# A change to a kernel

A Trainium2 kernel in raw Bass. Each change is traced through the code before it is run; then its result is given, and at the end why.

## The inputs

From the reference program:

~~~python
D_MODEL = 1024
BATCH = 1
SEQ = 256
DEPTH = 2
N_META = 16
N_MIXERS = 2
N_A_LAYERS = (DEPTH + 1) // 2
N_B_LAYERS = DEPTH // 2
DA_HEADS = 8
DA_HEAD_DIM = D_MODEL // (2 * DA_HEADS)
DA_V_DIM = 2 * DA_HEAD_DIM
Q_BLOCK = 128
SUBLN_EPS = 1e-5
RW_HEAD_DIM = 64
RW_HEADS = D_MODEL // RW_HEAD_DIM
RW_DECAY_LORA = 64
RW_AAA_LORA = 64
RW_GATE_LORA = 160
RW_N_MIX = 6
RW_LNX_EPS = 64e-5
D_FF = 2816
N_EXPERTS = 8
TOP_K = 2
D_FF_EXPERT = 3584
LN_EPS = 1e-5
DEEPNORM_ALPHA = (2.0 * DEPTH) ** 0.25
DEEPNORM_BETA = (8.0 * DEPTH) ** -0.25
N_EVEN = (DEPTH + 1) // 2
N_ODD = DEPTH // 2
MLA_HEADS = 8
MLA_Q_RANK = 384
MLA_KV_RANK = 256
MLA_NOPE = 64
MLA_ROPE = 32
MLA_V = 64
MLA_QK = MLA_NOPE + MLA_ROPE
RET_HEADS = 8
RET_DK = 64
RET_DV = 64
RET_CHUNK = 128
RET_DECAY_BASE = 5.0
GLA_HEADS = 4
GLA_DK = 128
GLA_DV = 256
GLA_GATE_RANK = 16
GLA_TAU = 16.0
GLA_CHUNK = 64
CONV_W = 3
ROPE_THETA = 10000.0
EPS = 1e-6
EVEN_OUT = MLA_HEADS * MLA_V + RET_HEADS * RET_DV
def setup_inputs(seed=0):
    out = dict(first_inputs(seed))
    for name, value in second_inputs(seed + 1).items():
        if name != "x":
            out[name + "_2"] = value
    return out
def setup_inputs(seed=0):
    import zlib
    import numpy as np
    out = dict(_drawn_inputs(seed))
    spreads = {}
    factors = {'attn_lam_k2': 5.596,
     'attn_subln_g': 2.674,
     'rw_k_k': 3.286,
     'rw_lnx_g': 3.473,
     'rw_lnx_b': 3.015,
     'mla_q_norm_2': 8.0,
     'mla_kv_norm_2': 8.0,
     'mla_q_head_norm_2': 8.0,
     'mla_k_head_norm_2': 8.0,
     'ret_out_norm_2': 18.808,
     'mix_norm_odd_2': 2.926,
     'gla_b_gate_fwd_2': 3.871,
     'gla_b_gate_bwd_2': 3.927,
     'gla_out_norm_2': 19.209,
     'ffn_conv_b_2': 13.97,
     'ffn_norm_2': 8.0}
    for name, (base, spread) in spreads.items():
        noise = np.random.default_rng([zlib.crc32(name.encode()), seed]).standard_normal(out[name].shape)
        drawn = base * np.exp(spread * noise) if base else spread * noise
        out[name] = __import__('jax').numpy.asarray(drawn.astype(out[name].dtype))
    for name, factor in factors.items():
        out[name] = (out[name] * factor).astype(out[name].dtype)
    return out
~~~

## The kernel

This version passes the check below. Parts that the changes do not touch are left out, as marked.

~~~python
import numpy as np
import concourse.bass as bass
from concourse import mybir
from contextlib import ExitStack, nullcontext
D, T0, T1, C = 1024, 272, 256, 56
FF, FE, NE = 2816, 3584, 8
ALPHA = float(4.0 ** 0.25)
LAM_INIT = 0.8 - 0.6 * float(np.exp(0.0))
BW = 3072
RING = 3
SLOTS = 2
PIECE = 1024
# ... lines 13 to 113 left out
        p.append((n, 8, fm(lambda inp, n=n: inp[f"rw_{n}"][0])))
# ... lines 115 to 134 left out
    at, out = 0, {}
    for name, n, _ in items:
# ... lines 137 to 140 left out
    at, n = columns(items)
# ... lines 142 to 146 left out
def consts():
    f = np.float32
    p = np.arange(128)
    e8 = np.arange(8)
    def full(n):
        return lambda _: np.full((128, 128), 1.0 / n, f)
    blk = ((p[:, None] // 64) == (p[None, :] // 64)).astype(f)
    i64, j64 = np.arange(64)[None, :], (p % 64)[:, None]
    c = [("ident", 128, lambda _: np.eye(128, dtype=f)),
         ("o1024", 128, full(1024)), ("o128", 128, full(128)), ("o256", 128, full(256)), ("o384", 128, full(384)),
         ("blk", 128, lambda _: blk), ("blk64", 128, lambda _: blk / f(64)),
         ("gm0", 64, lambda _: (j64 <= i64).astype(f)), ("gm1", 64, lambda _: (j64 > i64).astype(f))]
# ... lines 159 to 164 stand in the diff
def distances():
    q = np.arange(384).reshape(3, 128).T
    negd = -np.abs(q[:, :, None] - np.arange(T0)[None, None, :]).astype(np.float32)
    return [("negd", 3 * T0, lambda _: negd.reshape(128, -1))]
def relatives():
    j2 = np.arange(256).reshape(2, 128).T
    rel = (np.arange(256)[None, None, :] - j2[:, :, None]).astype(np.float32)
    return [("relp", 512, lambda _: np.maximum(rel, 0).reshape(128, -1)),
            ("reln", 512, lambda _: np.maximum(-rel, 0).reshape(128, -1))]
def scan_consts():
    f = np.float32
    s, t = (np.arange(128) % 64)[:, None], np.arange(64)[None, :]
    c = [("gm0", 2 * C, lambda _: np.concatenate([s < t[:, 0:C], s <= t[:, 0:C]], axis=1).astype(f)),
         ("gm1", 2 * C, lambda _: np.concatenate([s > t[:, 0:C], s >= t[:, 0:C]], axis=1).astype(f)),
         ("id2", 64, lambda _: (s == t).astype(f))]
    for lv in range(6):
        def level(a, b, lv=lv):
            return ((a >> (lv + 1)) == (b >> (lv + 1))) & (((a >> lv) & 1) == 0) & (((b >> lv) & 1) == 1)
        c.append((f"lu{lv}", 64, lambda _, level=level: level(s, t).astype(f)))
        c.append((f"ld{lv}", 64, lambda _, level=level: level(t, s).astype(f)))
# ... lines 185 to 188 left out
    for n, a in (("begin0", at0), ("begin1", at1)):
        c.append((n, T0, lambda _, a=a: np.broadcast_to(a[None], (128, T0))))
    c.append(("w2", D, lambda inp: np.reshape(inp["rw_w2"][0], (128, D))))
    c.append(("a2", D, lambda inp: np.reshape(inp["rw_a2"][0], (128, D))))
    return c
def moe_consts():
    p = np.arange(128)
    f = np.float32
    return [("iota", 128, lambda _: np.broadcast_to(p.astype(f)[None], (128, 128))),
            ("lt", 128, lambda _: (p[:, None] < p[None, :]).astype(f)),
# ... lines 199 to 206 stand in the diff
    def __init__(self, sem):
        self.sem, self.n, self.at = sem, 0, {}
    def on(self, *key):
        self.n += 1
        if key:
            assert self.at.setdefault(key, self.n) == self.n, key
        return self.sem, 1
    def mark(self, *key):
        assert self.at.setdefault(key, self.n) == self.n, key
    def now(self):
        return self.sem, self.n
# ... lines 218 to 223 left out
    def wait_ge(self, *events):
        for sem, v in events:
            if v > self.past.get(id(sem), 0):
                self.eng.wait_ge(sem, v)
                self.past[id(sem)] = v
# ... lines 229 to 244 left out
        self.at, self.gone = {}, {}
# ... lines 246 to 248 left out
    def take(self, key, n=1):
        b = self.turn
        if b % n or b + n > 8:
            b = -(-b // n) * n % 8
        self.turn = (b + n) % 8
        free = [ev for k in self.held[b:b + n] if k is not None for ev in self.gone.get(k, ())]
        self.held[b:b + n] = [key] * n
        self.at[key] = b
        return b, free
# ... lines 258 to 260 left out
def split_plan(blocks):
    flat = [(t, bi, x) for bi, (b, _) in enumerate(blocks) for t, x in b]
    high, low, slot, before = {}, {}, {}, {}
    at = {"next": 0, "piece": 0, "low": None, "ahead": True}
    held = [None] * SLOTS
    def low_part(turn):
        if at["low"]:
            low.setdefault(turn, []).append(at["low"])
            at["low"] = None
# ... lines 270 to 309 left out
def build(nc, x_d, ws_d, par_d, con_d, dis_d, scn_d, rel_d, ow_d, moe_d, pos_d, out_d):
    fp32, i32, u32, f32r = mybir.dt.float32, mybir.dt.int32, mybir.dt.uint32, mybir.dt.float32r
    ALU, ACT, AX = mybir.AluOpType, mybir.ActivationFunctionType, mybir.AxisListType
    MUL, ADD, SUB, MAXO = ALU.mult, ALU.add, ALU.subtract, ALU.max
    ctx = ExitStack()
    with ctx:
# ... lines 316 to 322 left out
        par_t, con_t, pos_t = sb("par", [128, np_]), sb("con", [128, nc_]), sb("pos", [128, 8], i32)
        flag_t = sb("flag", [128, 8], i32)[:, 0:1]
        xt = sb("xt", [128, 8 * T0])
        AB = 8 * T0
        XW = AB + 112
        NL = 2 * SLOTS * BW + 4 * XW
# ... lines 329 to 334 left out
        scan_t = sb("scan_t", [128, NL])
# ... lines 336 to 346 left out
        ps_t = ctx.enter_context(nc.psum_tensor("ps", [128, 8, 512], fp32))
        PS = ps_t[:, :, :]
        def par(n):
            return par_t[:, pc[n][0]:pc[n][0] + pc[n][1]]
        def con(n):
            return con_t[:, cc[n][0]:cc[n][0] + cc[n][1]]
        def cut(t, off, *shape):
            n = int(np.prod(shape))
            assert off + n <= t.shape[1], (off, shape, t.shape)
            v = t[:, off:off + n]
            if len(shape) == 2:
                v = v.rearrange("p (a b) -> p a b", a=shape[0])
            if len(shape) == 3:
                v = v.rearrange("p (a b c) -> p a b c", a=shape[0], b=shape[1])
            return v
        def at(off, *shape):
            return cut(arena, off, *shape)
        def bc(v, *shape):
            return v.broadcast_to([v.shape[0], *shape])
        def f32(v):
            return v.bitcast(fp32)
        pe, dv, ac, po = (Signal(sem(f"s_{n}_done")) for n in ("pe", "dve", "act", "pool"))
        s_in = {n: sem(f"s_in_{n}") for n in ("x", "par", "con", "pos", "dis", "scn", "rel", "ow", "moe")}
        IN_X, IN_PAR, IN_CON, IN_POS, IN_DIS, IN_SCN, IN_REL, IN_OW, IN_MOE = (
# ... lines 371 to 376 left out
        psum = Banks()
        every = [pe, dv, ac, po, *few_of, *many_of]
        def bar(*key):
            return [s[key] for s in (pe, dv, ac, po)]
# ... lines 381 to 383 left out
        for n, (t, _, _) in enumerate(flat):
# ... lines 385 to 397 left out
        def split_low(w, e, turn, *free):
            for bi, p in low_at.get(turn, ()):
                if p != 2:
                    c, s = piece_of(bi, p), slot_of[bi]
                    w.wait_ge(ac["high", bi, p], *slot_free(bi), *free)
                    e.tensor_tensor(sl[s][:, c], ring[:, bi % RING, c], f32(sh[s][:, c]), SUB).then_inc(*dv.on("low", bi, p))
        def split_low_pool(w, e, turn, *free):
            for bi, p in low_at.get(turn, ()):
                if p == 2:
                    c, s = piece_of(bi, p), slot_of[bi]
                    w.wait_ge(ac["high", bi, p], *slot_free(bi), *free)
                    e.tensor_tensor(sl[s][:, c], ring[:, bi % RING, c], f32(sh[s][:, c]), SUB).then_inc(*po.on("low", bi, p))
# ... lines 410 to 426 left out
        def high_part(e, x, k, src):
            n = src.shape[1]
            e.activation(x.h[:, k:k + n, :], src, ACT.Copy).then_inc(*ac.on("high", x.name, k))
        def low_part(w, e, x, k, src):
            n = src.shape[1]
            w.wait_ge(ac["high", x.name, k], dv.now())
            e.tensor_tensor(x.l[:, k:k + n, :], src, f32(x.h[:, k:k + n, :]), SUB).then_inc(*dv.on("low", x.name, k))
# ... lines 434 to 470 left out
        def colsum_pe(w, e, key, mat, src, n, T, *begin):
            b, free = psum.take(key)
            w.wait_ge(*free, IN_CON, *begin)
            for k in range(n):
                last = e.matmul(PS[:, b, 0:T], con(mat), src[:, k, :], start=k == 0, stop=k == n - 1)
            last.then_inc(*pe.on(*key))
        def layer_norm_pe(w, e, key, src, tmp, T, *begin):
# ... lines 478 to 480 left out
            for k in range(8):
                w.wait_ge(ac[key, "square", k])
                last = e.matmul(PS[:, b, 0:T], con("o1024"), tmp[:, k, :], start=k == 0, stop=k == 7)
            last.then_inc(*pe.on(key, "var"))
        def layer_norm_dve(w, e, key, src, dst, small, T, g, x):
            b = psum[key, "mean"]
            for k in range(8):
                w.wait_ge(pe[key, "mean"], dv.now())
                e.tensor_tensor(src[:, k, :], src[:, k, :], PS[:, b, 0:T], SUB).then_inc(*dv.on(key, "centred", k))
            psum.gone[key, "mean"] = [dv.now()]
            b = psum[key, "var"]
            w.wait_ge(pe[key, "var"], dv.now())
            e.tensor_scalar(small, PS[:, b, 0:T], 1e-5, None, ADD).then_inc(*dv.on(key, "eps"))
            psum.gone[key, "var"] = [dv.now()]
            w.wait_ge(ac[key, "root"])
            e.reciprocal(small, small).then_inc(*dv.on())
            w.wait_ge(IN_PAR)
            for k in range(8):
                w.wait_ge(dv.now())
                e.scalar_tensor_tensor(out=src[:, k, :], in0=src[:, k, :], scalar=par(g)[:, k:k + 1], in1=small, op0=MUL, op1=MUL).then_inc(
# ... lines 501 to 503 left out
        def layer_norm_act(w, e, key, src, dst, tmp, small, bb, x, *free):
            for k in range(8):
                w.wait_ge(dv[key, "centred", k])
                e.activation(tmp[:, k, :], src[:, k, :], ACT.Square).then_inc(*ac.on(key, "square", k))
            w.wait_ge(dv[key, "eps"])
            e.activation(small, small, ACT.Sqrt).then_inc(*ac.on(key, "root"))
            for k in range(8):
                w.wait_ge(dv[key, "scaled", k])
                e.activation(dst[:, k, :], src[:, k, :], ACT.Identity, bias=par(bb)[:, k:k + 1]).then_inc(*ac.on(key, "out", k))
# ... lines 513 to 515 left out
        def rms_norm_pe(w, e, key, tmp, n, T, mat):
            b, free = psum.take((key, "var"))
            w.wait_ge(*free, IN_CON)
            for k in range(n):
                w.wait_ge(ac[key, "square", k])
# ... lines 521 to 536 left out
            e.tensor_scalar(small, PS[:, b, 0:T], 1e-6, None, ADD).then_inc(*dv.on(key, "eps"))
# ... lines 538 to 547 left out
        def staged(n, stages):
            for step in range(n + stages - 1):
                for j in range(stages - 1, -1, -1):
                    if 0 <= step - j < n:
                        yield j, step - j
# ... lines 553 to 615 left out
        def attention_dve(w, e):
# ... lines 617 to 677 left out
            e.tensor_scalar(lam[:, 6:7], par("subln"), 1.0 - LAM_INIT, None, MUL).then_inc(*dv.on())
            for j, h in staged(8, 4):
                if j == 1:
                    w.wait_ge(pe["sub", h], dv.now())
                    e.tensor_scalar(Qa[:, h, :], PS[:, psum["sub", h], 0:T0], 1e-5, None, ADD).then_inc(*dv.on("sub eps", h))
                    psum.gone["sub", h] = [dv.now()]
                if j == 2:
                    w.wait_ge(ac["sub root", h], dv.now())
                    e.reciprocal(Qa[:, h, :], Qa[:, h, :]).then_inc(*dv.on())
# ... lines 687 to 699 left out
        def attention_act(w, e):
# ... lines 701 to 747 left out
            for j, h in staged(8, 4):
                if j == 0:
                    w.wait_ge(ac["values", h], pe["scores", 23])
                    e.activation(Qa[:, h, :], Oa[:, h, :], ACT.Square).then_inc(*ac.on("sub squares", h))
                if j == 1:
                    w.wait_ge(dv["sub eps", h])
                    e.activation(Qa[:, h, :], Qa[:, h, :], ACT.Sqrt).then_inc(*ac.on("sub root", h))
# ... lines 755 to 775 left out
        def hidden_pool(w, e, H, f, src, ready):
            w.wait_ge(ready, ac["hidden", H.name, f])
            e.tensor_tensor(H.l[:, f, :], src, f32(H.h[:, f, :]), SUB).then_inc(*po.on("hidden", H.name, f))
# ... lines 779 to 788 left out
        def ffn_act(w, e):
            w.wait_ge(*bar("attention"))
            for n, i in enumerate(tiles["ffn_gu"]):
                f, s = n // 2, f_sg[n // 2 % 2]
                split_high(w, e, i)
                if n % 2 == 0:
                    w.wait_ge(pe["ffn_gu", n], *([po["hidden", "ffn", f - 2]] if f > 1 else []))
                    e.activation(s[:, 0, :], PS[:, psum["ffn_gu", n], 0:T0], ACT.Sigmoid).then_inc(*ac.on("ffn sigmoid", f))
# ... lines 797 to 822 left out
        def ffn_pool(w, e):
            w.wait_ge(*bar("attention"))
# ... lines 825 to 832 left out
        Rr, Kr, KK, Vr, Yb = (at(i * AB, 8, T0) for i in range(5))
        DP = Yb
        hid_o = 5 * AB
        HW, HA, HG, HG2 = (at(hid_o + i * T0, T0) for i in range(4))
        tail_o = hid_o + 4 * T0
# ... lines 838 to 852 left out
        def project_dve(w, e):
            w.wait_ge(*bar("ffn"))
            e.tensor_scalar(DP[:, :, 0:1], X[:, :, 0:1], -1.0, None, MUL).then_inc(*dv.on())
            e.tensor_tensor(DP[:, :, 1:T0], X[:, :, 0:T0 - 1], X[:, :, 1:T0], SUB).then_inc(*dv.on())
            def step(m, k):
                if k:
                    low_part(w, e, x_mix[m], k - 1, XS[:, (k - 1) % 4, None, :])
                if k < 8:
                    v = XS[:, k % 4, :]
                    before = ac["high", f"mix{m}", k - 4] if k > 3 else ac["high", f"mix{m - 1}", k + 4] if m else None
                    w.wait_ge(dv.now(), IN_PAR, *([before] if before else []))
                    e.scalar_tensor_tensor(out=v, in0=DP[:, k, :], scalar=par(f"mu0{m}")[:, k:k + 1], in1=X[:, k, :], op0=MUL, op1=ADD).then_inc(*dv.on())
                    w.wait_ge(dv.now(), po["next difference"])
                    e.scalar_tensor_tensor(out=v, in0=DN[:, k, :], scalar=par(f"mu1{m}")[:, k:k + 1], in1=v, op0=MUL, op1=ADD).then_inc(*dv.on("mixed", m, k))
# ... lines 867 to 883 left out
            for j, k in staged(8, 3):
                if j == 0:
                    w.wait_ge(ac["rkv1", 7])
                    e.tensor_scalar(KK[:, k, :], Kr[:, k, :], par("k_k")[:, k:k + 1], None, MUL).then_inc(*dv.on("kk", k))
                if j == 2:
                    w.wait_ge(ac["kk root", k])
                    e.tensor_scalar(nrm[:, k, :], nrm[:, k, :], 1e-12, None, MAXO).then_inc(*dv.on())
                    w.wait_ge(dv.now())
                    e.reciprocal(nrm[:, k, :], nrm[:, k, :]).then_inc(*dv.on())
                    w.wait_ge(dv.now())
                    e.tensor_tensor(KK[:, k, :], KK[:, k, :], nrm[:, k, :], MUL).then_inc(*dv.on())
            dv.mark("project")
        def project_act(w, e):
            w.wait_ge(*bar("ffn"))
# ... lines 898 to 918 left out
            e.activation(HW, PS[:, psum["lw", 0], 0:T0], ACT.Tanh).then_inc(*ac.on())
# ... lines 920 to 924 left out
            e.activation(HA, PS[:, psum["la", 0], 0:T0], ACT.Copy).then_inc(*ac.on())
            psum.gone["la", 0] = [ac.now()]
            for n, i in enumerate(tiles["lg"]):
# ... lines 928 to 930 left out
                e.activation((HG, HG2[0:32])[n], PS[0:r, psum["lg", n], 0:T0], ACT.Sigmoid).then_inc(*ac.on())
                psum.gone["lg", n] = [ac.now()]
            for j, k in staged(8, 3):
                if j == 0:
                    w.wait_ge(dv["kk", k])
                    e.activation(nrm[:, k, :], KK[:, k, :], ACT.Square).then_inc(*ac.on("kk square", k))
                if j == 1:
                    w.wait_ge(pe["kk", k])
                    e.activation(nrm[:, k, :], PS[:, psum["kk", k], 0:T0], ACT.Sqrt).then_inc(*ac.on("kk root", k))
                    psum.gone["kk", k] = [ac.now()]
            ac.mark("project")
        def project_pool(w, e):
            w.wait_ge(*bar("ffn"))
            e.tensor_scalar(DN[:, :, T0 - 1:T0], X[:, :, T0 - 1:T0], -1.0, None, MUL).then_inc(*po.on())
            e.tensor_tensor(DN[:, :, 0:T0 - 1], X[:, :, 1:T0], X[:, :, 0:T0 - 1], SUB).then_inc(*po.on("next difference"))
# ... lines 946 to 953 left out
        def sn(name):
            return scn[:, sc[name][0]:sc[name][0] + sc[name][1]]
        ka_rest = cut(scan_t, 8 * 8 * T0 + ns, 8)
        ring_flat = ring[:, :, :].rearrange("p a b -> p (a b)")
        class Direction:
            def __init__(self, n, t, o):
# ... lines 960 to 973 left out
                self.mask = sn(f"gm{n}")
                self.x_level, self.y_level = ("lu", "ld") if n == 0 else ("ld", "lu")
                self.x_side, self.y_side = (1, 0) if n == 0 else (0, 1)
        dirs = [Direction(0, ring_flat, 0), Direction(1, arena, tail_o)]
# ... lines 978 to 984 left out
            return v.rearrange("q i (b s m) -> q i b s m", s=2, m=m)[:, :, :, s, :]
        def halves(v, lv):
            return v.rearrange("q (i b m) -> q i b m", i=8, m=2 ** lv)
        def level_mask(name, lv, s):
            m = side(sn(f"{name}{lv}").bitcast(u32), lv, s)
            return m[:, None, :, :].broadcast_to([128, 8, 32 // 2 ** lv, 2 ** lv])
# ... lines 991 to 1000 stand in the diff
            return c < 3 if n == 0 else c > 2
        def scan_pe(w, e):
            w.wait_ge(*bar("project"), IN_SCN)
            def steps(n):
                d = dirs[n]
                for hf in range(2):
                    for name, src in (("w2", HW), ("a2", HA)):
                        for i in range(4):
# ... lines 1009 to 1011 left out
                            e.matmul(PS[:, b, 0:T0], sn(name)[64 * n:64 * n + 64, c:c + 128], src[64 * n:64 * n + 64, :], start=True, stop=True).then_inc(
                                *pe.on(name, n, hf, i))
                        yield
                    yield
                w.wait_ge(dv["prepared", n, 1], IN_CON)
                for ci, c in enumerate(d.order):
# ... lines 1018 to 1082 left out
                    by, free = psum.take(("y", *u))
                    w.wait_ge(*free)
                    for i, p in HEADS:
                        e.matmul(PS[own(p), by, C * i:C * i + cn], d.Vt[own(p, cn), i, :], d.G[own(p, cn), 1, i, C:C + cn], start=i == 0, stop=False)
                    if ci:
                        for i, p in HEADS:
                            e.matmul(PS[own(p), by, C * i:C * i + cn], d.S[own(p), i, :], d.AR[own(p), 1, i, cs], start=False, stop=False)
                    yield
                    if ci < NC - 1:
# ... lines 1092 to 1095 left out
                        w.wait_ge(ac["N", *u])
                        for i, p in HEADS:
                            last = e.matmul(PS[own(p), b, 64 * i:64 * i + 64], d.BKt[own(p, cn), 0, i, :], d.N[own(p, cn), i, :], start=False, stop=i == 7)
                        last.then_inc(*pe.on("S", *u))
                        yield
                    w.wait_ge(ac["N", *u])
                    for i, p in HEADS:
# ... lines 1103 to 1109 stand in the diff
            w.wait_ge(*bar("project"))
            def steps(n):
                d = dirs[n]
                for hf in range(2):
                    d0 = slice(4 * hf, 4 * hf + 4)
                    t1, t2, cum = d.t1[hf], d.t2[hf], d.AR[:, 0, d0, :]
                    for name, dst, bias in (("w2", t1, f"w0{n}"), ("a2", t2, f"a0{n}")):
                        for i in range(4):
                            w.wait_ge(pe[name, n, hf, i])
                            e.activation(dst[:, i, :], PS[:, psum[name, n, hf, i], 0:T0], ACT.Sigmoid, bias=par(bias)[:, 4 * hf + i:4 * hf + i + 1]).then_inc(
                                *ac.on("sigmoid", name, n, hf, i))
                            psum.gone[name, n, hf, i] = [ac.now()]
                        if name == "a2":
                            w.wait_ge(ac.now(), dv["k_a rest"])
                            for i in range(4):
                                k = 4 * hf + i
                                e.activation(d.BK[:, 1, k, :], t2[:, i, :], ACT.Identity, scale=par("k_a")[:, k:k + 1], bias=ka_rest[:, k:k + 1]).then_inc(*ac.on())
                            ac.mark("key factors", n, hf)
                        yield
                    w.wait_ge(dv["cumulated", n, hf])
                    e.activation(d.AR[:, 1, d0, :], cum, ACT.Exp, scale=lam_w).then_inc(*ac.on("decay", n, hf))
                    w.wait_ge(po["keys", n, hf])
                    e.activation(t2, cum, ACT.Exp, scale=-lam_w).then_inc(*ac.on("inverse decay", n, hf))
                    w.wait_ge(dv["shifted", n, hf])
                    e.activation(t1, t1, ACT.Exp, scale=lam_w).then_inc(*ac.on("decay before", n, hf))
                    yield
                for ci, c in enumerate(d.order):
# ... lines 1137 to 1147 left out
                    yield
                    for lv in range(1, 6):
# ... lines 1150 to 1152 left out
                        yield
                        yield
# ... lines 1155 to 1157 left out
                    yield
                    w.wait_ge(pe["N", *u])
                    e.activation(d.N, eights(psum["N", *u]), ACT.Copy).then_inc(*ac.on("N", *u))
                    psum.gone["N", *u] = [ac.now()]
                    yield
                    if ci < NC - 1:
                        yield
                    if y_first(n, c):
                        w.wait_ge(pe["y", *u])
# ... lines 1167 to 1173 stand in the diff
            e.tensor_scalar(ka_rest, par("k_a"), -1.0, 1.0, MUL, ADD).then_inc(*dv.on("k_a rest"))
            def steps(n):
                d = dirs[n]
                for hf in range(2):
                    d0 = slice(4 * hf, 4 * hf + 4)
                    kk, r = KK[:, d0, :], Rr[:, d0, :]
                    t1, t2 = d.t1[hf], d.t2[hf]
                    A, R, B, K = d.AR[:, 0, d0, :], d.AR[:, 1, d0, :], d.BK[:, 0, d0, :], d.BK[:, 1, d0, :]
                    for i in range(4):
# ... lines 1183 to 1186 left out
                        e.tensor_tensor_scan(cum, sn(f"begin{n}"), ld, 0.0, MUL, ADD).then_inc(*dv.on())
                    dv.mark("cumulated", n, hf)
                    w.wait_ge(dv.now())
                    e.tensor_tensor(t1, A, t1, SUB).then_inc(*dv.on("shifted", n, hf))
                    yield
                    yield
# ... lines 1193 to 1206 left out
                    e.scalar_tensor_tensor(out=A, in0=kk, scalar=-1.0, in1=t1, op0=MUL, op1=MUL).then_inc(*dv.on("prepared", n, hf))
                    yield
                for ci, c in enumerate(d.order):
# ... lines 1210 to 1235 left out
                    yield
                    yield
                    if ci < NC - 1:
# ... lines 1239 to 1245 left out
                            e.tensor_tensor(d.S, d.S, decay, MUL).then_inc(*dv.on("S", *u))
                        else:
                            e.tensor_tensor(d.S, eights(b), decay, MUL).then_inc(*dv.on("S", *u))
                            psum.gone["S", *u] = [dv.now()]
                        yield
                    if not y_first(n, c):
                        b = psum["y", *u]
                        w.wait_ge(pe["y", *u], ac["y", c])
                        y = Yb[:, :, c0:c0 + cn]
# ... lines 1255 to 1261 stand in the diff
            def steps(n):
                d = dirs[n]
                for hf in range(2):
                    d0 = slice(4 * hf, 4 * hf + 4)
                    B, K = d.BK[:, 0, d0, :], d.BK[:, 1, d0, :]
                    yield
                    w.wait_ge(ac["sigmoid", "a2", n, hf, 3])
                    e.tensor_tensor(B, KK[:, d0, :], d.t2[hf], MUL).then_inc(*po.on())
                    w.wait_ge(ac["key factors", n, hf])
                    e.tensor_tensor(K, K, Kr[:, d0, :], MUL).then_inc(*po.on("keys", n, hf))
                    yield
                    yield
                for ci in range(NC):
                    u = (n, ci)
                    w.wait_ge(*([pe["N", n, ci - 1]] if ci else [dv["prepared", n, 1]]))
                    for v in (d.X, d.Y):
                        e.tensor_copy(v, sn("id2")[:, None, :].broadcast_to([128, 8, 64])).then_inc(*po.on())
                    po.mark("identity", *u)
# ... lines 1280 to 1332 stand in the diff
            ac.mark("out")
# ... lines 1334 to 1370 stand in the diff
                e.scalar_tensor_tensor(out=Rr[:, n, :], in0=X[:, n, :], scalar=ALPHA, in1=PS[:, psum["rw_o", n], 0:T0], op0=MUL, op1=ADD).then_inc(*dv.on())
                psum.gone["rw_o", n] = [dv.now()]
            dv.mark("rw_o")
            layer_norm_dve(w, e, "ln10", Rr, X, at(2 * AB, T0), T0, "ln_g10", None)
            dv.mark("out")
        def out_pool(w, e):
# ... lines 1377 to 1389 stand in the diff
        T = T1
        XA = 8 * T
        Xm = X[:, :, 16:T0]
        SP2 = [(0, 128), (128, 128)]
        NF = FE // 128
        NU = NE * NF
# ... lines 1396 to 1398 left out
        def take(*shape):
            nonlocal moe_o
            v = cut(moe_ar, moe_o, *shape)
            moe_o += int(np.prod(shape))
            return v
        m_con = take(nm)
        iota, before, ones = (m_con[:, mc[n][0]:mc[n][0] + 128] for n in ("iota", "lt", "ones"))
        YA = take(2, 1024)
        lg, gt, s8 = take(2, 8), take(2, 8), take(2, 8)
        gq, g2 = take(2, 8, 8), take(2, 8, 8)
# ... lines 1409 to 1446 left out
        def router_pe(w, e):
            w.wait_ge(*bar("out"))
            _, bi, x0 = flat[i_router]
# ... lines 1450 to 1463 left out
            for j in range(2):
# ... lines 1465 to 1468 left out
                last.then_inc(*pe.on("by token", j))
            b, free = psum.take(("gathered",), 2)
            w.wait_ge(*free, dv["chosen"], po["by token", 1])
# ... lines 1472 to 1483 left out
        def router_dve(w, e):
            w.wait_ge(*bar("out"))
            for j in range(2):
                w.wait_ge(pe["logits", j])
                e.tensor_tensor(lg[:, j, :], PS[:, psum["logits", j], 0:8], par("b_router"), ADD).then_inc(*dv.on())
# ... lines 1489 to 1492 left out
            e.tensor_tensor(lg, lg, bc(s1[:, 0:2, None], 2, 8), SUB).then_inc(*dv.on("logits less max"))
# ... lines 1494 to 1496 left out
            e.reciprocal(s1[:, 2:4], s1[:, 0:2]).then_inc(*dv.on())
            w.wait_ge(dv.now())
            e.tensor_tensor(lg, lg, bc(s1[:, 2:4, None], 2, 8), MUL).then_inc(*dv.on())
            w.wait_ge(dv.now())
            for j in range(2):
# ... lines 1502 to 1504 left out
                e.tensor_tensor(g2[:, j], pj, pe_, ALU.is_equal).then_inc(*dv.on())
                w.wait_ge(dv.now(), IN_CON)
                e.tensor_tensor(g2[:, j], g2[:, j], con("before").rearrange("p (e j) -> p e j", e=8), MUL).then_inc(*dv.on())
                w.wait_ge(dv.now())
                e.tensor_tensor(gq[:, j], gq[:, j], g2[:, j], ADD).then_inc(*dv.on())
# ... lines 1510 to 1518 left out
            e.reciprocal(s1[:, 2:4], s1[:, 0:2]).then_inc(*dv.on())
            w.wait_ge(dv.now())
            e.tensor_tensor(gt, gt, bc(s1[:, 2:4, None], 2, 8), MUL).then_inc(*dv.on("gates"))
# ... lines 1522 to 1535 left out
            e.tensor_tensor(routed(0)[1], PS[:, b:b + 2, :], f32(routed(0)[0]), SUB).then_inc(*dv.on("gathered low"))
            psum.gone["gathered",] = [dv.now()]
            dv.mark("router")
        def router_act(w, e):
# ... lines 1540 to 1544 left out
            for j in range(2):
                src = PS[:, psum["by token", j]:psum["by token", j] + 2, :]
                w.wait_ge(pe["by token", j], pe["after", "rw_o"])
                e.activation(by_token(xh, j).rearrange("p (n c) -> p n c", n=2), src, ACT.Copy).then_inc(*ac.on())
                e.activation(XT[:, j, :].rearrange("p (n c) -> p n c", n=2), src, ACT.Copy).then_inc(*ac.on("by token", j))
# ... lines 1550 to 1553 left out
        def router_pool(w, e):
            w.wait_ge(*bar("out"))
            e.dma_start(m_con, moe_d).then_inc(s_in["moe"], 16)
            for i, (a, z) in enumerate(SLICES):
                w.wait_ge(ac["moe high", i])
                e.tensor_tensor(sl[0][:, a:z], raw(0)[:, a:z], f32(sh[0][:, a:z]), SUB).then_inc(s_fp if i == 2 else s_fd, 1)
            for j in range(2):
                w.wait_ge(ac["by token", j])
                e.tensor_tensor(by_token(xl, j), XT[:, j, :], f32(by_token(xh, j)), SUB).then_inc(*po.on("by token", j))
# ... lines 1563 to 1623 left out
        def few_act(w, e):
# ... lines 1625 to 1640 left out
            def kept(x):
                w.wait_ge(pf["down", NF * (x + 1) - 1], af["choice turned", x], *([pf["scattered", x - 1, 1]] if x else []))
                e.activation(OE[0].rearrange("p (n c) -> p n c", n=2), PS[:, 4:6, :], ACT.Identity, scale=gate_of[x % 2]).then_inc(*af.on("kept", x))
            for u in range(NU + 1):
# ... lines 1645 to 1653 left out
                if u < NU:
                    w.wait_ge(pf["up", u, 1], *([vf["product", u - 2]] if u > 1 else []))
                    e.activation(sg_few[u % 2][:, 0, :], PS[:, u % 2, 0:128], ACT.Sigmoid).then_inc(*af.on("sigmoid", u))
# ... lines 1657 to 1662 left out
        def few_dve(w, e):
# ... lines 1664 to 1667 left out
            def gather(x):
                h, l = routed(x)
                w.wait_ge(af["x high", x])
                e.tensor_tensor(l, PS[:, 6:8, :], f32(h), SUB).then_inc(*vf.on("x low", x))
            def low(u, i):
                if u < NU:
# ... lines 1674 to 1676 left out
                    e.tensor_tensor(l, raw(u)[:, a:z], f32(h), SUB).then_inc(s_fd if i < 2 else s_fp, 1)
            def kept(x):
                w.wait_ge(af["kept", x])
                v = [t.rearrange("p (n c) -> p n c", n=2) for t in OE]
                e.scalar_tensor_tensor(out=v[1], in0=PS[:, 4:6, :], scalar=gate_of[x % 2], in1=f32(v[0]), op0=MUL, op1=SUB).then_inc(*vf.on("kept", x))
# ... lines 1682 to 1690 left out
            for u in range(NU + 1):
# ... lines 1692 to 1695 left out
                if u:
                    w.wait_ge(af["hidden", u - 1])
                    e.tensor_tensor(H_moe.l[:, (u - 1) % 3, 0:128], PS[:, 2, 128 * ((u - 1) % 2):128 * ((u - 1) % 2) + 128],
                                    f32(H_moe.h[:, (u - 1) % 3, 0:128]), SUB).then_inc(*vf.on("hidden", u - 1))
# ... lines 1700 to 2629 left out
                    e.tensor_tensor(RGo, RGo, gate_sg, MUL).then_inc(*po.on("gate"))
# ... lines 2631 to 2730 left out
        def _(e):
            pe_program(Lane(e), e)
        @block.vector
        def _(e):
            dve_program(Lane(e), e)
        @block.scalar
        def _(e):
            act_program(Lane(e), e)
        @block.gpsimd
        def _(e):
            pool_program(Lane(e), e)
        @block.sync
        def _(e):
            sp_program(Lane(e), e)
def host_inputs(inp):
    inp = {k: np.asarray(v) for k, v in inp.items()}
# ... lines 2747 to 2766 left out
~~~

## The check

Each version is built for the chip and then run in the instruction-level simulator with its race detector on. The run must end, and the outputs must be finite and agree with the reference within bounds. A version can fail by a data race, a semaphore race, a deadlock, NaN or inf, wrong values, a read of memory that it has not written, or a refusal by the build. The simulator fills memory that was never written with NaN and refuses most reads of bytes that still belong to an earlier tile.

## Change 1, to the kernel above

~~~diff
--- before.py
+++ after.py
@@ -159,6 +159,9 @@
     for h in (16, 32):
         inv = (f(10000.0) ** (-np.arange(h, dtype=f) / f(h))).astype(f)
         c.append((f"inv{h}", h, lambda _, inv=inv: np.broadcast_to(inv[None], (128, len(inv)))))
+    c.append(("centre", 128, lambda _: (np.eye(128) - blk / 64).astype(f)))
+    head_of = (np.arange(30)[None, :] - 14 == p[:, None] // 64).astype(f)
+    c.append(("heads64", 30, lambda _: head_of / f(64)))
     c.append(("s256", 7, lambda _: np.broadcast_to(((np.arange(7) == 3) / f(256)).astype(f)[None], (128, 7))))
     c.append(("before", 64, lambda _: np.broadcast_to((e8[None, :] < e8[:, None]).astype(f).reshape(1, 64), (128, 64))))
     return c
@@ -199,8 +202,7 @@
             ("ones", 128, lambda _: np.ones((128, 128), f))]
 def out_weights():
     return [("g2", D, lambda inp: inp["rw_g2"][0, 0:128]),
-            ("g2b", D, lambda inp: inp["rw_g2"][0, 128:160]),
-            ("a2", D, lambda inp: np.reshape(inp["rw_a2"][0], (128, D)))]
+            ("g2b", D, lambda inp: inp["rw_g2"][0, 128:160])]
 SETS = {"dis_d": distances, "scn_d": scan_consts, "rel_d": relatives, "ow_d": out_weights, "moe_d": moe_consts}
 class Signal:
     known = False
@@ -991,10 +993,15 @@
         def eights(b, n=64):
             return PS[:, b, 0:8 * n].rearrange("q (i t) -> q i t", i=8)
         PREPARE = 6
-        def streams(steps):
+        VV, va1 = KK, HW
+        def streams(steps, bonus):
             runs = [steps(n) for n in range(2)]
             for _ in range(PREPARE):
                 next(runs[0])
+            for _ in range(PREPARE + 2):
+                for g in runs:
+                    next(g)
+            runs.append(bonus())
             while runs:
                 runs = [g for g in runs if next(g, "end") != "end"]
         def y_first(n, c):
@@ -1103,7 +1110,19 @@
                         last = e.matmul(PS[own(p), by, C * i:C * i + cn], d.N[own(p, cn), i, :], d.G[own(p, cn), 0, i, C:C + cn], start=False, stop=i == 7)
                     last.then_inc(*pe.on("y", *u))
                     yield
-            streams(steps)
+            def bonus():
+                for k in range(8):
+                    for n in range(2):
+                        b, free = psum.take(("out a", n, k))
+                        w.wait_ge(*free)
+                        e.matmul(PS[:, b, 0:T0], sn("a2")[64 * n:64 * n + 64, 128 * k:128 * k + 128], HA[64 * n:64 * n + 64, :], start=True, stop=True).then_inc(
+                            *pe.on("out a", n, k))
+                    yield
+                    yield
+                    yield
+                    colsum_pe(w, e, ("quad", k), "blk", VV[:, k:k + 1, :], 1, T0, dv["quad", k])
+                    yield
+            streams(steps, bonus)
             pe.mark("scan")
         lam_w = -float(np.exp(-0.5))
         def scan_act(w, e):
@@ -1167,7 +1186,15 @@
                         e.activation(Yb[:, :, c0:c0 + cn], eights(psum["y", *u], C)[:, :, 0:cn], ACT.Copy).then_inc(*ac.on("y", c))
                         psum.gone["y", *u] = [ac.now()]
                     yield
-            streams(steps)
+            def bonus():
+                for k in range(8):
+                    for n, v in ((0, VV[:, k, :]), (1, va1)):
+                        w.wait_ge(pe["out a", n, k], dv["prepared", 1, 1], *([po["out b", k - 1]] if n and k else []))
+                        e.activation(v, PS[:, psum["out a", n, k], 0:T0], ACT.Sigmoid, bias=par(f"a0{n}")[:, k:k + 1]).then_inc(*ac.on("out a", n, k))
+                        psum.gone["out a", n, k] = [ac.now()]
+                    for _ in range(4):
+                        yield
+            streams(steps, bonus)
             ac.mark("scan")
         def scan_dve(w, e):
             w.wait_ge(*bar("project"), IN_SCN, IN_PAR)
@@ -1255,7 +1282,21 @@
                         e.tensor_tensor(y, y, eights(b, C)[:, :, 0:cn], ADD).then_inc(*dv.on())
                         psum.gone["y", *u] = [dv.now()]
                     yield
-            streams(steps)
+            def bonus():
+                for k in range(8):
+                    va = VV[:, k, :]
+                    yield
+                    yield
+                    w.wait_ge(po["out a", k])
+                    e.scalar_tensor_tensor(out=va, in0=va, scalar=2.0, in1=Kr[:, k, :], op0=ADD, op1=MUL).then_inc(*dv.on())
+                    w.wait_ge(dv.now())
+                    e.scalar_tensor_tensor(out=va, in0=va, scalar=par("r_k")[:, k:k + 1], in1=Rr[:, k, :], op0=MUL, op1=MUL).then_inc(*dv.on("quad", k))
+                    yield
+                    yield
+                    w.wait_ge(pe["quad", k], dv.now())
+                    e.tensor_tensor(va, PS[:, psum["quad", k], 0:T0], Vr[:, k, :], MUL).then_inc(*dv.on("bonus", k))
+                    psum.gone["quad", k] = [dv.now()]
+            streams(steps, bonus)
             dv.mark("scan")
         def scan_pool(w, e):
             w.wait_ge(*bar("project"), IN_SCN)
@@ -1280,53 +1321,61 @@
                     for _ in range(16 if ci < NC - 1 else 15):
                         yield
                     yield
-            streams(steps)
+            def bonus():
+                for k in range(8):
+                    yield
+                    va = VV[:, k, :]
+                    w.wait_ge(ac["out a", 1, k])
+                    e.tensor_tensor(va, va, va1, ADD).then_inc(*po.on("out b", k))
+                    w.wait_ge(po.now())
+                    e.tensor_scalar(va, va, -2.0, par("k_a")[:, k:k + 1], ADD, MUL).then_inc(*po.on("out a", k))
+                    for _ in range(3):
+                        yield
+            streams(steps, bonus)
             po.mark("scan")
         oc, nw = columns(out_weights())
         ow = at(tail_o, nw)
-        VB, VV = at(tail_o + nw, 3, T0), at(tail_o + nw + 3 * T0, 3, T0)
-        SM, VA = (cut(scan_t, 2 * SLOTS * BW + i * XW, 8, T0) for i in (1, 3))
+        rs = at(tail_o + nw, T0)
+        YG, SQ = (cut(scan_t, 2 * SLOTS * BW + i * XW, 8, T0) for i in (1, 3))
         x_ro = Parts("rwkv out", 0, 8, T0, 1)
         def wo(name, k):
             return ow[:, oc[name][0] + 128 * k:oc[name][0] + 128 * k + 128]
         def out_pe(w, e):
-            w.wait_ge(*bar("scan"), IN_OW)
-            for j, k in staged(8, 5):
-                if j == 0:
-                    colsum_pe(w, e, ("y mean", k), "blk64", Yb[:, k:k + 1, :], 1, T0)
-                    for n in range(2):
-                        b, free = psum.take(("out a", n, k))
-                        w.wait_ge(*free)
-                        e.matmul(PS[:, b, 0:T0], wo("a2", k)[64 * n:64 * n + 64, :], HA[64 * n:64 * n + 64, :], start=True, stop=True).then_inc(*pe.on("out a", n, k))
-                if j == 1:
-                    colsum_pe(w, e, ("y var", k), "blk64", SM[:, k:k + 1, :], 1, T0, ac["y square", k])
-                    colsum_pe(w, e, ("quad", k), "blk", VA[:, k:k + 1, :], 1, T0, dv["quad", k])
-                if j == 3:
-                    b, free = psum.take(("gate", k))
-                    w.wait_ge(*free)
-                    e.matmul(PS[:, b, 0:T0], wo("g2", k), HG, start=True, stop=False)
-                    e.matmul(PS[:, b, 0:T0], wo("g2b", k)[0:32, :], HG2[0:32, :], start=False, stop=True).then_inc(*pe.on("gate", k))
+            w.wait_ge(*bar("scan"))
+            for k in range(8):
+                b, free = psum.take(("centred", k))
+                w.wait_ge(*free, IN_CON)
+                e.matmul(PS[:, b, 0:T0], con("centre"), Yb[:, k, :], start=True, stop=True).then_inc(*pe.on("centred", k))
+            b, free = psum.take(("y var",))
+            w.wait_ge(*free)
+            for k in range(8):
+                w.wait_ge(ac["y square", k])
+                last = e.matmul(PS[0:16, b, 0:T0], con("heads64")[:, 14 - 2 * k:30 - 2 * k], SQ[:, k, :], start=k == 0, stop=k == 7)
+            last.then_inc(*pe.on("y var"))
+            for k in range(8):
+                b, free = psum.take(("gate", k))
+                w.wait_ge(*free, IN_OW)
+                e.matmul(PS[:, b, 0:T0], wo("g2", k), HG, start=True, stop=False)
+                e.matmul(PS[:, b, 0:T0], wo("g2b", k)[0:32, :], HG2[0:32, :], start=False, stop=True).then_inc(*pe.on("gate", k))
+                b, free = psum.take(("y scale", k))
+                w.wait_ge(*free, dv["y scales"])
+                for p in range(2):
+                    last = e.matmul(PS[64 * p:64 * p + 64, b, 0:T0], bc(con("ident")[0:16, 2 * k + p:2 * k + p + 1], 64), rs[0:16, :], start=True, stop=True)
+                last.then_inc(*pe.on("y scale", k))
             linear_pe(w, e, "rw_o", x_ro, T0)
             layer_norm_pe(w, e, "ln10", Rr, Kr, T0, dv["rw_o"])
             pe.mark("out")
         def out_act(w, e):
             w.wait_ge(*bar("scan"))
             split_high(w, e, "rwkv out")
-            for j, k in staged(8, 5):
-                if j == 0:
-                    for n, v in ((0, VA[:, k, :]), (1, VB[:, k % 3, :])):
-                        w.wait_ge(pe["out a", n, k], *([po["out b", k - 3]] if n and k > 2 else []))
-                        e.activation(v, PS[:, psum["out a", n, k], 0:T0], ACT.Sigmoid, bias=par(f"a0{n}")[:, k:k + 1]).then_inc(*ac.on("out a", n, k))
-                        psum.gone["out a", n, k] = [ac.now()]
-                if j == 1:
-                    w.wait_ge(dv["y centred", k])
-                    e.activation(SM[:, k, :], Yb[:, k, :], ACT.Square).then_inc(*ac.on("y square", k))
-                if j == 2:
-                    w.wait_ge(dv["y eps", k])
-                    e.activation(SM[:, k, :], SM[:, k, :], ACT.Sqrt).then_inc(*ac.on("y root", k))
-                if j == 4:
-                    w.wait_ge(dv["gated", k])
-                    high_part(e, x_ro, k, Yb[:, k:k + 1, :])
+            for k in range(8):
+                w.wait_ge(pe["centred", k])
+                e.activation(SQ[:, k, :], PS[:, psum["centred", k], 0:T0], ACT.Square).then_inc(*ac.on("y square", k))
+            w.wait_ge(dv["y eps"])
+            e.activation(rs[0:16, :], rs[0:16, :], ACT.Sqrt).then_inc(*ac.on("y root"))
+            for k in range(8):
+                w.wait_ge(dv["gated", k])
+                high_part(e, x_ro, k, Yb[:, k:k + 1, :])
             for i in tiles["rw_o"]:
                 split_high(w, e, i)
             layer_norm_act(w, e, "ln10", Rr, X, Kr, at(2 * AB, T0), "ln_b10", None)
@@ -1334,37 +1383,28 @@
         def out_dve(w, e):
             w.wait_ge(*bar("scan"))
             split_low(w, e, "rwkv out")
-            for j, k in staged(8, 5):
-                y, va = Yb[:, k, :], VA[:, k, :]
-                if j == 1:
-                    w.wait_ge(pe["y mean", k])
-                    e.tensor_tensor(y, y, PS[:, psum["y mean", k], 0:T0], SUB).then_inc(*dv.on("y centred", k))
-                    psum.gone["y mean", k] = [dv.now()]
-                    w.wait_ge(po["out a", k])
-                    e.scalar_tensor_tensor(out=va, in0=va, scalar=2.0, in1=Kr[:, k, :], op0=ADD, op1=MUL).then_inc(*dv.on())
-                    w.wait_ge(dv.now())
-                    e.scalar_tensor_tensor(out=va, in0=va, scalar=par("r_k")[:, k:k + 1], in1=Rr[:, k, :], op0=MUL, op1=MUL).then_inc(*dv.on("quad", k))
-                if j == 2:
-                    w.wait_ge(pe["y var", k])
-                    e.tensor_scalar(SM[:, k, :], PS[:, psum["y var", k], 0:T0], 64e-5, None, ADD).then_inc(*dv.on("y eps", k))
-                    psum.gone["y var", k] = [dv.now()]
-                    w.wait_ge(pe["quad", k])
-                    e.tensor_tensor(VV[:, k % 3, :], PS[:, psum["quad", k], 0:T0], Vr[:, k, :], MUL).then_inc(*dv.on())
-                    psum.gone["quad", k] = [dv.now()]
-                if j == 3:
-                    w.wait_ge(ac["y root", k])
-                    e.reciprocal(SM[:, k, :], SM[:, k, :]).then_inc(*dv.on())
-                    w.wait_ge(dv.now())
-                    e.tensor_tensor(y, y, SM[:, k, :], MUL).then_inc(*dv.on())
-                    w.wait_ge(dv.now())
-                    e.tensor_scalar(y, y, par("lnx_g")[:, k:k + 1], par("lnx_b")[:, k:k + 1], MUL, ADD).then_inc(*dv.on())
-                    w.wait_ge(dv.now())
-                    e.tensor_tensor(y, y, VV[:, k % 3, :], ADD).then_inc(*dv.on("out sum", k))
-                    w.wait_ge(dv.now(), pe["gate", k])
-                    e.tensor_tensor(y, y, PS[:, psum["gate", k], 0:T0], MUL).then_inc(*dv.on("gated", k))
-                    psum.gone["gate", k] = [dv.now()]
-                if j == 4:
-                    low_part(w, e, x_ro, k, Yb[:, k:k + 1, :])
+            for k in range(8):
+                w.wait_ge(ac["y square", k], IN_PAR)
+                e.tensor_scalar(YG[:, k, :], PS[:, psum["centred", k], 0:T0], par("lnx_g")[:, k:k + 1], None, MUL).then_inc(*dv.on("y by g", k))
+                psum.gone["centred", k] = [dv.now()]
+            w.wait_ge(pe["y var"])
+            e.tensor_scalar(rs[0:16, :], PS[0:16, psum["y var",], 0:T0], 64e-5, None, ADD).then_inc(*dv.on("y eps"))
+            psum.gone["y var",] = [dv.now()]
+            w.wait_ge(ac["y root"])
+            e.reciprocal(rs[0:16, :], rs[0:16, :]).then_inc(*dv.on("y scales"))
+            for k in range(8):
+                y, yg = Yb[:, k, :], YG[:, k, :]
+                w.wait_ge(pe["y scale", k], dv.now())
+                e.tensor_tensor(yg, yg, PS[:, psum["y scale", k], 0:T0], MUL).then_inc(*dv.on())
+                psum.gone["y scale", k] = [dv.now()]
+                w.wait_ge(dv.now())
+                e.scalar_tensor_tensor(out=y, in0=yg, scalar=par("lnx_b")[:, k:k + 1], in1=VV[:, k, :], op0=ADD, op1=ADD).then_inc(*dv.on())
+                w.wait_ge(dv.now(), pe["gate", k])
+                e.tensor_tensor(y, y, PS[:, psum["gate", k], 0:T0], MUL).then_inc(*dv.on("gated", k))
+                psum.gone["gate", k] = [dv.now()]
+                if k:
+                    low_part(w, e, x_ro, k - 1, Yb[:, k - 1:k, :])
+            low_part(w, e, x_ro, 7, Yb[:, 7:8, :])
             for n, i in enumerate(tiles["rw_o"]):
                 split_low(w, e, i)
                 w.wait_ge(pe["rw_o", n])
@@ -1377,13 +1417,6 @@
             w.wait_ge(*bar("scan"))
             e.dma_start(ow, ow_d).then_inc(s_in["ow"], 16)
             split_low_pool(w, e, "rwkv out")
-            for j, k in staged(8, 5):
-                if j == 1:
-                    va = VA[:, k, :]
-                    w.wait_ge(ac["out a", 1, k])
-                    e.tensor_tensor(va, va, VB[:, k % 3, :], ADD).then_inc(*po.on("out b", k))
-                    w.wait_ge(po.now())
-                    e.tensor_scalar(va, va, -2.0, par("k_a")[:, k:k + 1], ADD, MUL).then_inc(*po.on("out a", k))
             for i in tiles["rw_o"]:
                 split_low_pool(w, e, i)
             po.mark("out")
~~~

### Trace

1. The diff in order.
   - `consts`: adds `centre` (128 columns) and `heads64` (30).
   - `out_weights`: drops `a2`.
   - `streams`: takes a `bonus` generator, which joins after `PREPARE` steps of run 0 and 8 rounds of both runs. `VV = KK`, `va1 = HW`.
   - `scan_pe`, `scan_act`, `scan_dve`, `scan_pool`: each gains `bonus`, with banks `("out a", n, k)` and `("quad", k)`.
   - Buffers: `rs` after `ow`; `YG` and `SQ` in `scan_t`.
   - `out_pe`, `out_act`, `out_dve`: rewritten around `centred`, `y var`, `y scale` and `gate`. `out_pool` loses its loop.

2. Constants. `head_of[p, c]` is 1 where c - 14 = p // 64. The slice `[14 - 2k : 30 - 2k]` puts that one at column 2k + p // 64. At k=0 the slice is 14:30, at k=3 it is 8:24, and at k=7 it is 0:16, all inside 30. Row 2k+h of the result is the mean square of head h of block k. `centre` is I - blk/64, which is symmetric, so `lhsT.T @ Yb` is y minus its head mean. `con_t` grows by 158 fp32, 632 bytes per partition; the partition's total cannot be formed from the printed lines.

3. Rounds of `bonus`. PE: `out a` in round 4k, three yields, `quad` in 4k+3, one yield. ACT: sigmoids in 4k, four yields. Pool: one yield, work in 4k+1, three yields. DVE: quad product in 4k+2, product with `Vr` in 4k+4. Every engine yields four times per k. For k=0 the rounds are 0, 0, 1, 2, 3, 4; for k=4 they are 16, 16, 17, 18, 19, 20; for k=7 the last DVE work is in round 32. No bonus wait looks to a later round.

4. Does `VV = KK` overwrite KK while it is read? The ACT write waits `dv["prepared", 1, 1]`. That instruction computes A from `kk` and `t1`. `t1` comes from the "decay before" Exp, issued on ACT after `w.wait_ge(po["keys", n, hf])`, and `po` "keys" follows the Pool read `KK[:, d0, :] * d.t2`. Run 0 is six steps ahead, so its prepared instructions come earlier on DVE. Lines 1193 to 1206 are left out, but the final read of `kk` is printed. All KK reads precede the write.

5. Is HW free for `va1`? Its readers are the "w2" matmuls, whose results ACT itself consumed as sigmoids after `pe[name, n, hf, i]`. The out phase reads HA, HG and HG2, not HW. For reuse, ACT waits `po["out b", k - 1]` before the n=1 write: nothing at k=0, out b 3 at k=4, out b 6 at k=7. Pool reads `va1` in exactly the instruction that carries that event. Closed.

6. The chain over `VV[:, k, :]`: ACT writes the n=0 sigmoid, and Pool waits `ac["out a", 1, k]`, which follows it on ACT. Pool waits `po.now()` between its two instructions, as the Trainium skill on GPSIMD demands where another core's bytes matter. DVE waits `po["out a", k]`, then `dv.now()`. PE waits `dv["quad", k]`. The final DVE write waits `pe["quad", k]`, so the PE read is over. The formula, ((s - 2) k_a + 2) Kr r_k Rr, is the removed one. Printed scan lines only read Rr, Kr and Vr. Pool touches no PSUM.

7. Bank turns during the scan: can PE wait for a bank whose release needs a later PE instruction? Round 4k adds two takes and 4k+3 adds one. `out a` is released by ACT in its own round, `quad` by DVE in the next. The longest printed hold is "y": taken, then one yield, the S take, another yield, then the closing matmul. Between take and closing come one S take, at most three bonus takes (rounds 4k+3 and 4k+4), and two rounds of the other run. With one-bank takes, the eighth take after "y" returns to its bank, so the other run would need four takes in those two rounds. Its level steps are in lines 1018 to 1082, left out. The question stays open; nothing printed shows the cycle.

8. `out_pe`, first part. Eight `centred` takes fill eight banks; `y var` returns to the bank of centred 0 and waits its `gone`. That event is DVE's "y by g" 0, which waits `ac["y square", 0]`, in turn on `pe["centred", 0]`, so there is no loop. ACT reads the bank first and DVE only after ACT's event, so the two never meet in one bank; the Trainium skill on PSUM says even two readers collide. The `y var` group is alone in its bank, start at k=0 and stop at k=7, M=16.

9. `y scale`: the stationary operand is `con("ident")[0:16, 2k+p]` broadcast to 64 columns, so each of 64 outputs is row 2k+p of `rs`. At k=7, p=1 the column is 15, inside 16. Outputs begin at partitions 0 and 64, different quadrants, so two starts do not clear each other's bits. `rs[0:16]` is written by DVE eps, ACT Sqrt and DVE reciprocal, each waiting for the one before, and PE waits `dv["y scales"]`. K is 16 on both operands. Gate k and y scale k alternate through the banks, so gate 4 waits gate 0 or an equally early release, which DVE gives without any later PE work. Single-element keys `("y var",)` agree in `take`, `at` and `gone`.

10. `out_dve` and `out_act`. `YG` is (y - mean)·g, times 1/sd, plus lnx_b, plus VV, times gate: the removed algebra. DVE's write of `Yb` comes after all the "y square" events, hence after PE read Yb. `low_part` for k-1 waits `ac["high", ...]`, which waits `dv["gated", k-1]`; block 7 follows the loop. Since the removed loop held `po["out a"]`, its order now rests on `bar("scan")`, which marks all engines after `bonus`.

11. Space and lifetimes. `YG` spans 14576 to 16752 and `SQ` 19152 to 21328, below NL = 21440, at the slots of the old SM and VA. `scn` under SQ has its last reads, "a2" included, before the barrier. `ow` is 2048 wide and `rs` begins right after it, inside the old extent. `at(2 * AB, T0)`, the small buffer of ln10, is `VV[:, 0, :]`; DVE writes it after rw_o, long after its own read of VV. `IN_OW` is waited before the first gate matmul, `IN_CON` before centred, `IN_PAR` on DVE.

12. Weighing. No fault follows from the printed lines. The riskiest new access is ACT's write into KK, closed by `dv["prepared", 1, 1]`. The remaining exposure is a bank cycle from the added takes in hidden level steps, which would be a deadlock. The forecast is a pass.

Verdict before the run: it passes the check (chance of passing: 77 in 100).

### Result

The version passed the check. It also gave the right result on a Trainium2 chip.

## Why change 1 passed

A near version failed with a data race:

~~~text
PsumBankConflict: PSUM bank conflict (core 0): DVE READ(ps) and the earlier Activation READ(ps) both use PSUM bank 4, partitions 0-31, and nothing orders them: the earlier instruction is Activation instruction #624 and engine DVE is only synchronized with Activation instructions through #622.
Prior Instruction I-46342 : ACT Activation wait:S[s_pe_done]>=474 out=[dt.float32@scan_t_set+19152:[[21440, 128], [1, 272]]] in=[dt.float32@ps_set+2048:[[4096, 128], [1, 272]], 0, 1, 0] func=ActivationFunctionType.Square  update:S[s_act_done]++1
[cut]
~~~

From that version to this one:

~~~diff
--- before.py
+++ after.py
@@ -1385,7 +1385,7 @@
             split_low(w, e, "rwkv out")
             for k in range(8):
-                w.wait_ge(pe["centred", k], IN_PAR)
+                w.wait_ge(ac["y square", k], IN_PAR)
                 e.tensor_scalar(YG[:, k, :], PS[:, psum["centred", k], 0:T0], par("lnx_g")[:, k:k + 1], None, MUL).then_inc(*dv.on("y by g", k))
-                psum.gone["centred", k] = [dv.now(), ac["y square", k]]
+                psum.gone["centred", k] = [dv.now()]
             w.wait_ge(pe["y var"])
             e.tensor_scalar(rs[0:16, :], PS[0:16, psum["y var",], 0:T0], 64e-5, None, ADD).then_inc(*dv.on("y eps"))
~~~

The easiest break is in `out_act` and `out_dve`: two engines read each `("centred", k)` bank. ACT squares it into `SQ` after `pe["centred", k]`, and DVE multiplies the same bank by `lnx_g` into `YG`. Neither needs the other's data, so only an explicit wait keeps them apart. This version has it: DVE issues `w.wait_ge(ac["y square", k], IN_PAR)` before its read. ACT's event itself follows `pe["centred", k]`, so the matmul is covered too, and releasing the bank with `[dv.now()]` alone also covers ACT's read.

The near version had DVE wait only on `pe["centred", k]`. Its message names a DVE READ(ps) against an Activation READ(ps). The prior instruction is a Square writing `scan_t_set+19152`, which is `SQ` at k=0 (4·3072 + 3·2288), and reading `ps_set+2048`, which is bank 4 (2048/512). DVE was synchronized only through Activation #622, not #624. Adding `ac["y square", k]` to that version's release list guarded the next PE write, not the simultaneous reads.

The deciding rule comes from the message and from the Trainium skill's page on PSUM: two engines on one bank and quadrant collide, reads against reads included. The near version on a chip: not run.

The trace in hindsight. The forecast was right. Step 8 decided it: "ACT reads the bank first and DVE only after ACT's event" is exactly the order that the near version lacked, with the right rule cited. One statement in step 5 is false: after the change the out phase reads HG and HG2 but not HA, since the HA matmuls moved into the scan's `bonus`. The conclusion of step 5 about HW does not depend on it. Step 12 ranked the KK write as riskiest, while the near run shows the shared `centred` bank to be a real hazard as well. Step 7 left a bank cycle through the left-out level steps open; the completed run settles that none closes. Step 2 could not form the partition's total; the build settles that 158 more columns fit. Step 4's "All KK reads precede the write" also rests on left-out lines of the chunk loops, which it did not say; the run reported no race on KK.

To carry over. When a change makes a second engine read the same PSUM bank, check that one reader waits on the other's event; waiting on the matmul alone, or listing both readers in the bank's release, does not order the two reads.
